# A change to a kernel

A Trainium2 kernel in raw Bass. Each change is traced through the code before it is run; then its result is given, and at the end why.

## The inputs

From the reference program:

~~~python
D_MODEL = 1024
BATCH = 1
SEQ = 512
DEPTH = 2
PLE_DIM = 256
EPS = 1e-6
BLOCK = 128
SB_HEADS = 8
SB_DIM = 64
SB_WIDTH = SB_HEADS * SB_DIM
HG_HEADS = 4
HG_DK = 128
HG_DV = 128
HG_QK = HG_HEADS * HG_DK
HG_V = HG_HEADS * HG_DV
HG_CHUNK = 64
AB_SPLITS = [SB_WIDTH] * 3 + [HG_QK] * 2 + [HG_V] * 2
AB_IN = sum(AB_SPLITS)
AB_OUT = SB_WIDTH + HG_V
SW_HEADS = 16
SW_KV_HEADS = 4
SW_DIM = 64
SW_GROUP = SW_HEADS // SW_KV_HEADS
WINDOW = 128
C_IN = (SW_HEADS + 2 * SW_KV_HEADS) * SW_DIM
C_OUT = SW_HEADS * SW_DIM
N_BUCKETS = 32
MAX_DISTANCE = 128
D_FF = 2816
CONV_W = 3
N_EVEN = (DEPTH + 1) // 2
N_ODD = DEPTH // 2
DEPTH_2 = 1
CHUNK = 64
Q_BLOCK = 128
DIFF_HEADS = 8
DIFF_DH = 64
DIFF_W = DIFF_HEADS * 2 * DIFF_DH
CH_HEADS = 8
CH_DH = 64
CH_W = CH_HEADS * CH_DH
CH_LEFT = 8
REL_CLIP = 128
PEER_HEADS = 8
PEER_NKEYS = 128
PEER_NEXP = PEER_NKEYS * PEER_NKEYS
PEER_DKEY = 128
PEER_TOPK = 16
PEER_BLOCK = 128
IN_COLS = sum(IN_SIZES)
_drawn_inputs = setup_inputs
def setup_inputs(seed=0):
    out = dict(first_inputs(seed))
    for name, value in second_inputs(seed + 1).items():
        if name != "x":
            out[name + "_2"] = value
    return out
def setup_inputs(seed=0):
    import zlib
    import numpy as np
    out = dict(_drawn_inputs(seed))
    spreads = {}
    factors = {'mix_norm': 3.307,
     'hg_out_norm': 5.742,
     'q_norm': 8.0,
     'k_norm': 8.0,
     'sinks': 8.0,
     'ffn_norm': 3.113,
     'ffn_conv_b': 3.078,
     'ple_norm': 8.0,
     'norm1_w_2': 6.333,
     'b_gate_2': 8.0,
     'diff_lq1_2': 8.0,
     'diff_lk1_2': 5.402,
     'diff_lq2_2': 4.599,
     'diff_lk2_2': 3.41,
     'diff_subln_w_2': 8.0,
     'chunk_rel_bias_2': 8.0,
     'norm2_w_2': 8.0,
     'peer_wq_2': 6.434,
     'peer_keys_2': 6.447,
     'peer_u_2': 7.09,
     'peer_v_2': 6.433,
     'final_norm_w_2': 2.782}
    for name, (base, spread) in spreads.items():
        noise = np.random.default_rng([zlib.crc32(name.encode()), seed]).standard_normal(out[name].shape)
        drawn = base * np.exp(spread * noise) if base else spread * noise
        out[name] = __import__('jax').numpy.asarray(drawn.astype(out[name].dtype))
    for name, factor in factors.items():
        out[name] = (out[name] * factor).astype(out[name].dtype)
    return out
~~~

## The kernel

This version passes the check below. Parts that the changes do not touch are left out, as marked.

~~~python
import math
from contextlib import ExitStack, contextmanager
import numpy as np
import concourse.bass as bass
import concourse.mybir as mybir
F32 = mybir.dt.float32
F32R = mybir.dt.float32r
U32 = mybir.dt.uint32
I32 = mybir.dt.int32
ACT = mybir.ActivationFunctionType
ALU = mybir.AluOpType
AX = mybir.AxisListType
P = 128
TOKENS = 512
BLOCKS = TOKENS // P
DENSE_BLOCKS = BLOCKS - 1
DENSE = DENSE_BLOCKS * P
D_MODEL = 1024
D_TILES = D_MODEL // P
# ... lines 20 to 31 left out
FF_TILES = 2816 // P
CONV = 3
PLE_TILES = 2
# ... lines 35 to 47 left out
    at, out = 0, {}
# ... lines 49 to 54 left out
def t5_bucket(distance):
    exact = BUCKETS // 2
    large = exact + (np.log(np.maximum(distance, exact) / exact) / math.log(MAX_DISTANCE / exact)
                     * (BUCKETS - exact)).astype(np.int32)
    return np.where(distance < exact, np.maximum(distance, 0), np.minimum(large, BUCKETS - 1))
def constants():
    row, col = np.arange(P)[:, None], np.arange(P)[None, :]
    c = {}
    c["ident"] = row == col
    c["ones"] = np.ones((P, P))
    c["neg_tri"] = np.where(row >= col, -1.0, 0.0)
    c["neg_ones"] = -np.ones((P, P))
    c["neg_mask"] = np.where(row >= col, NEG, 0.0)
    c["strict"] = row < col
    c["head_pair"] = (row // 64) == (col // 64)
    c["iota"] = np.broadcast_to(col, (P, P))
    y = np.arange(TOKENS)[None, :]
    c["distance"] = np.where((row < 64) & (y >= 448), 1e32, np.abs(row + 384 - y))
    levels = [((row // (2 * m)) == (col // (2 * m))) & (row % (2 * m) < m) & (col % (2 * m) >= m)
              for m in (64, 32, 16, 8, 4, 2, 1)]
    masks = np.concatenate(levels + [row == col], axis=1)
    c["slopes"] = np.broadcast_to(np.exp2(-8.0 * np.arange(1, 9) / DIFF_HEADS), (P, DIFF_HEADS))
    c["eps"] = np.full((P, 1), EPS)
    u = np.arange(2 * WINDOW + P - 1)[None, :]
    distance = 2 * WINDOW - 1 - u
    band = (distance >= 0) & (distance < WINDOW)
    buckets = np.where(row < BUCKETS, (t5_bucket(distance) == row) & band,
                       np.where((row == BUCKETS) & ~band, NEG, 0.0))
    resident = np.concatenate([np.broadcast_to(c[n], (P, w)).astype(np.float32)
                               for n, w in CONST_WIDTHS.items()], axis=1)
    return resident, masks.astype(np.float32), buckets.astype(np.float32)
# ... lines 86 to 106 left out
def over_slots(eng, first, count, step):
    rounds = count // UNROLL if count >= 2 * UNROLL else 0
    if rounds:
        with eng.Fori(0, rounds) as r:
            for j in range(UNROLL):
                step(j, r * UNROLL + j, (first + j) % RING, r * (UNROLL // RING) + (first + j) // RING)
    for j in range(UNROLL * rounds, count):
        step(j % UNROLL, j, (first + j) % RING, (first + j) // RING)
# ... lines 115 to 126 left out
class Core:
    def __init__(self, nc, ctx, dram):
# ... lines 129 to 138 left out
        self.banks = ctx.enter_context(nc.psum_tensor("banks", [P, 8, 512], F32))
# ... lines 140 to 146 left out
        self.filled = self.sem("dense_filled")
# ... lines 148 to 154 left out
    def sbuf(self, name, shape):
        return self.ctx.enter_context(self.nc.sbuf_tensor(name, shape, F32))
    @contextmanager
    def scope(self, at=None):
        before = self.pointer
# ... lines 160 to 162 left out
        self.pointer = before
    def take(self, columns, dtype=F32):
        self.named += 1
        at = self.arena + self.pointer
# ... lines 167 to 170 left out
    def reserve(self, name, count):
        before = self.counts.get(name, 0)
        self.counts[name] = before + count
        return before
    def sem(self, name):
        if self.period is None:
            return self.ctx.enter_context(self.nc.semaphore(name))
        self.period_sems.append(self.period.enter_context(self.nc.semaphore(name)))
        return self.period_sems[-1]
    def lasting(self, name):
        if name not in self.kept:
            self.kept[name] = self.ctx.enter_context(self.nc.semaphore(name))
        return self.kept[name]
    def sem_from_one(self, name):
        self.from_one.append(self.sem(name))
        return self.from_one[-1]
    def plan(self, periods):
        stages, before = [], []
        for make in periods:
            if len(before) == 2:
                before.pop(0)[0].close()
            self.period, self.period_sems, self.from_one = ExitStack(), [], []
            made = make()
            made.insert(0, Stage(tensor=self.opening(before[-1][1] if before else [], self.from_one), meet=False))
            before.append((self.period, self.period_sems))
            stages += made
        for period, _ in before:
# ... lines 198 to 201 left out
    def opening(cleared, from_one):
# ... lines 203 to 209 left out
        at, width = CONST_AT[name]
        return self.consts[:, at:at + width]
    def column(self, name, index=None):
        at, width = COLUMN_AT[name]
# ... lines 214 to 217 left out
        at = place * 2 * SLOT + n * P
# ... lines 219 to 226 left out
    def take_tiles(self, count):
        first = self.tiles
        self.tiles += count
        return first
# ... lines 231 to 236 left out
class Bank:
    def __init__(self, k, engine, event=None, index=None):
        self.k = k
        if index is None:
            index = k.next_bank
            k.next_bank = (index + 1) % 8
        self.memory = k.banks[:, index, :]
        self.before = k.users.get(index)
        k.fills += 1
        self.fill, self.free = k.fills, event
        if event is None:
            k.frees[engine] += 1
            self.free = k.freed[engine], k.frees[engine]
        k.users[index] = self
    def await_free(self, pe):
        if self.before is not None:
            pe.wait_ge(*self.before.free)
    def await_filled(self, eng):
        eng.wait_ge(self.k.filled, self.fill)
    def await_read(self, eng):
        eng.wait_ge(*self.free)
class Held:
    def __init__(self, k, index, free):
        self.memory, self.before, self.free = k.banks[:, index, :], k.users.get(index), free
        k.users[index] = self
    def await_free(self, pe):
        if self.before is not None:
            pe.wait_ge(*self.before.free)
# ... lines 265 to 276 left out
def accumulate(k, pe, bank, first, operand, ktiles, awaited):
    for kk in range(ktiles):
        if awaited:
            operand.await_tile(pe, kk)
        begun, last = split_product(k, bank.memory, weight(k, pe, first + kk), operand(kk), kk == 0, kk == ktiles - 1)
        if (first + kk) % SLOT_TILES == 0:
            k.release_previous(begun, (first + kk) // SLOT_TILES % RING)
    last.then_inc(k.filled, 1)
def accumulate_two(k, pe, banks, first, operand, begin):
    tiles = [(n, kk) for n in range(2) for kk in range(D_TILES - 1)] + [(n, D_TILES - 1) for n in range(2)]
    for n, kk in tiles:
        at = first + n * D_TILES + kk
# ... lines 289 to 297 left out
class Norm:
# ... lines 299 to 306 left out
    def reserve_sums(self):
        k = self.k
        self.sum_bank = Bank(k, "scalar")
        self.token_bank = Bank(k, "scalar") if self.by_token else None
        self.ready = k.reserve("inverted", 2 if self.by_token else 1) + 1
# ... lines 312 to 330 left out
    def tensor_sums(self, pe):
        k = self.k
        self.sum_bank.await_free(pe)
        pe.wait_ge(k.summed, self.summed + D_TILES - 1)
        k.nc.tensor.matmul(self.sum_bank.memory, k.const("ones"), self.total, start=True,
                           stop=True).then_inc(k.filled, 1)
        if self.by_token:
            self.token_bank.await_free(pe)
            for b in range(BLOCKS):
                mm = k.nc.tensor.matmul(self.token_bank.memory[:, b:b + 1], self.total[:, b * P:(b + 1) * P],
                                        k.const("ones")[:, 0:1], start=True, stop=True, skip_group_check=True)
            mm.then_inc(k.filled, 1)
# ... lines 343 to 359 left out
class Common:
    def __init__(self, k):
        self.work = [k.take(512) for _ in range(4)]
        self.rstd = k.take(512)
        self.embedding = k.take(PLE_TILES * 512)
        with k.scope(at=SMALL_AT):
            self.token_deviation, self.token_rstd = k.take(BLOCKS), k.take(BLOCKS)
        self.embedding_in = k.lasting("embedding_in")
def load_embedding(k, layer, common):
    def scalar(act):
        act.dma_start(common.embedding.rearrange("p (c t) -> p c t", c=PLE_TILES),
# ... lines 371 to 374 left out
    with k.scope(at=B_AT):
# ... lines 376 to 405 left out
def normed_heads(k, normed, tiles, evacuate, parts, width, value_of, meet=False):
    source = normed.out
    first = k.take_tiles(tiles * D_TILES)
    banks = [Bank(k, "vector") for _ in range(2)]
    normed.reserve_sums()
    banks += [Bank(k, "vector") for _ in range(tiles - 2)]
    span = width // P
    value_first = k.take_tiles(parts * D_TILES * span)
    value_banks = [[Bank(k, "scalar") for _ in range(BLOCKS)] for _ in range(parts)]
    group = SLOT_TILES // span
    def tensor(pe):
        accumulate_two(k, pe, banks[0:2], first, source, lambda n: banks[n].await_free(pe))
        normed.tensor_sums(pe)
        for n in range(2, tiles):
            banks[n].await_free(pe)
            accumulate(k, pe, banks[n], first + n * D_TILES, source, D_TILES, False)
# ... lines 422 to 451 left out
    stage.banks, stage.last_value = banks, value_banks[-1][-1]
    return stage
def residual_product(k, ktiles, source, normed, meet=False):
    first = k.take_tiles(D_TILES * ktiles)
    banks = [Bank(k, "vector") for _ in range(D_TILES)]
    normed.begin()
    def tensor(pe):
        for n in range(D_TILES):
            banks[n].await_free(pe)
            accumulate(k, pe, banks[n], first + n * ktiles, source, ktiles, n == 0 and isinstance(source, Operand))
# ... lines 462 to 474 left out
def feed_forward(k, layer, common, normed, after_norm):
# ... lines 476 to 478 left out
    first = k.take_tiles(2 * FF_TILES * D_TILES)
# ... lines 480 to 482 left out
    banks = []
    for s in range(FF_TILES):
        banks.append((Bank(k, "vector", (multiplied, pairs_before + s + 1)), Bank(k, "vector", (k.x_low, high_made + s + 1))))
        if s == 0:
            normed.reserve_sums()
    raw = [(common.work[2 * p], common.work[2 * p + 1]) for p in range(2)]
    def tensor(pe):
        accumulate_two(k, pe, banks[0], first, normed.out, lambda half: banks[0][half].await_free(pe))
        normed.tensor_sums(pe)
        for s in range(1, FF_TILES):
            for half in range(2):
                banks[s][half].await_free(pe)
                accumulate(k, pe, banks[s][half], first + (2 * s + half) * D_TILES, normed.out, D_TILES, False)
    def vector(dve):
# ... lines 497 to 516 left out
        def multiply(s):
            gate, up = banks[s]
            dve.wait_ge(silu_done, pairs_before + s + 1)
            dve.wait_ge(convolved, 4 * pairs_before + 4 * s + 4)
            v.tensor_tensor(up.memory, gate.memory, raw[s % 2][1], ALU.mult).then_inc(multiplied, 1)
        def low(s):
            gate, up = banks[s]
            dve.wait_ge(k.x_high, high_made + s + 1)
            v.tensor_tensor(act_in.low(s), up.memory, act_in.high(s).bitcast(F32), ALU.subtract).then_inc(k.x_low, 1)
        normed.vector_invert(dve)
        for s in range(FF_TILES + 2):
            if s < FF_TILES:
                scale(s)
            if 1 <= s <= FF_TILES:
                multiply(s - 1)
            if s < FF_TILES:
                convolve(s)
            if s >= 2:
                low(s - 2)
    def scalar(act):
        a = k.nc.scalar
        normed.scalar_root(act)
        def tap(s):
            for half in range(2):
                act.wait_ge(scaled, 2 * pairs_before + 2 * s + half + 1)
                if s >= 2:
                    act.wait_ge(multiplied, pairs_before + s - 1)
                a.activation(raw[s % 2][half], banks[s][half].memory, ACT.Identity,
                             bias=k.column(bias, s + half * FF_TILES),
                             scale=k.column(taps, s + (4 * FF_TILES + half * FF_TILES))).then_inc(tapped, 1)
        def silu(s):
            act.wait_ge(convolved, 4 * pairs_before + 4 * s + 4)
            a.activation(banks[s][0].memory, raw[s % 2][0], ACT.Silu).then_inc(silu_done, 1)
        def high(s):
            act.wait_ge(multiplied, pairs_before + s + 1)
            a.activation(act_in.high(s), banks[s][1].memory, ACT.Copy).then_inc(k.x_high, 1)
        for s in range(FF_TILES + 1):
            if s < FF_TILES:
                tap(s)
            if s >= 1:
                high(s - 1)
            if s < FF_TILES:
                silu(s)
    return [Stage(tensor, vector, scalar, meet=False),
            residual_product(k, FF_TILES, act_in, after_norm)]
def layer_embedding(k, layer, common, normed, after_norm):
    source = common.embedding
    split = Operand(k, k.take(2 * PLE_TILES * TOKENS, F32R), PLE_TILES)
    scaled, gated, mixed = (k.lasting("ple_" + s) for s in ("scaled", "gated", "mixed"))
    before = layer * D_TILES
# ... lines 567 to 589 stand in the diff
            dve.wait_ge(k.x_high, split.made_before + n + 1)
            v.tensor_tensor(split.low(n), cut(source, n * 512, 512), split.high(n).bitcast(F32),
                            ALU.subtract).then_inc(k.x_low, 1)
        normed.vector_invert(dve)
        for n in range(D_TILES):
            gate, embedding = banks[n]
            gate.await_filled(dve)
            v.tensor_tensor(gate.memory, gate.memory, normed.rstd, ALU.mult).then_inc(scaled, 1)
            if after_norm is not None and n >= 1:
                after_norm.vector_tile(dve, n - 1)
            gate.await_read(dve)
            embedding.await_filled(dve)
            v.tensor_tensor(embedding.memory, embedding.memory, gates[n % 2], ALU.mult).then_inc(mixed, 1)
            dve.wait_ge(mixed, before + n + 1)
            h = cut(k.h, n * 512, 512)
            v.tensor_tensor(h, embedding.memory, h, ALU.add).then_inc(k.freed["vector"], 1)
        if after_norm is not None:
            after_norm.vector_tile(dve, D_TILES - 1)
    def scalar(act):
        a = k.nc.scalar
        act.wait_ge(common.embedding_in, 16 * (layer + 1))
        for n in range(PLE_TILES):
            a.activation(split.high(n), cut(source, n * 512, 512), ACT.Copy).then_inc(k.x_high, 1)
        normed.scalar_root(act)
        for n in range(D_TILES):
            gate, embedding = banks[n]
            act.wait_ge(scaled, before + n + 1)
            if n >= 2:
                act.wait_ge(mixed, before + n - 1)
            a.activation(gates[n % 2], gate.memory, ACT.Sigmoid).then_inc(gated, 1)
            if after_norm is not None and n >= 1:
                banks[n - 1][1].await_read(act)
                after_norm.scalar_tile(act, n - 1)
        if after_norm is not None:
            banks[D_TILES - 1][1].await_read(act)
            after_norm.scalar_tile(act, D_TILES - 1)
    return Stage(tensor, vector, scalar, meet=after_norm is None)
class BiasRows:
    STORES = 2
    def __init__(self, k):
        self.k = k
        with k.scope(at=X_AT + 16 * KB):
# ... lines 632 to 634 left out
    def reserve(self):
        self.bank = Bank(self.k, "vector")
# ... lines 637 to 673 left out
def opening_layer(k, common, hn, after_norm):
# ... lines 675 to 678 left out
    normed = Norm(k, "mix0", hn, common, by_token=True)
# ... lines 680 to 684 left out
    with k.scope(at=X_AT):
        values_b, values_a = units(BLOCKS), units(BLOCKS)
        part, softplus, behind_0, behind_1, odd_queries = (k.take(n) for n in (1280, 1280, 256, 128, 512))
    with k.scope(at=B_AT):
        queries_a, keys_a, queries_b, keep, decay, forget = (units(4) for _ in range(6))
        k_turned, to_end, from_start, states = units(4)
    gathered, gated, squares, silu_gate = k_turned, to_end, from_start, decay
    difference, scores = forget[0:2], forget[2:4]
    q_part, k_part = common.work[0:2], common.work[2:4]
    with k.scope(at=B_AT):
        stick_high, head_low, head_high, stick_low = (units(4, F32R) for _ in range(4))
    masks, weights = common.embedding, part
    with k.scope(at=SMALL_AT + 64):
        columns = Columns(k, 40)
    zero, one, inverse, share, lower, rest, chunk_decay, sums, factor = (columns(4) for _ in range(9))
# ... lines 700 to 705 left out
    (lower_made, sigmoids, adjusted, logged_f, scanned, silu_q, cleared,
     subtracted, exped, parts, crossed, merged, turned_k, k_copied, decayed, updated, states_made, attended, squared,
     sized, rooted, inverted_o, gathered_up, turned_out, gated_up, silu_g) = (k.sem("head_" + s) for s in (
         "lower_made", "sigmoids", "adjusted", "logged", "scanned", "silu_q", "cleared", "subtracted", "exped", "parts",
         "crossed", "merged", "turned_k", "k_copied", "decayed", "updated", "states", "attended", "squared", "sized",
         "rooted", "inverted", "gathered", "turned_out", "gated", "silu_g"))
# ... lines 712 to 717 left out
    first = k.take_tiles(10 * D_TILES)
    made = [Bank(k, "vector") for _ in range(3)]
    normed.reserve_sums()
    rows.reserve()
    made += [Bank(k, "vector") for _ in range(7)]
    value_first = k.take_tiles(2 * D_TILES * BLOCKS)
    value_banks = [[Bank(k, "scalar", index=n) for n in (0, 1, 5, 6)] for _ in range(2)]
    dense_first = k.take_tiles(10 * D_TILES)
    dense = [Bank(k, "vector", index=n % 2) for n in range(10)]
    dense_place = [("gate", 0), ("query", 1), ("key", 1), ("gate", 1), ("query", 2), ("key", 2), ("gate", 2),
                   ("query", 3), ("key", 3), ("gate", 3)]
# ... lines 729 to 731 left out
    for t, count in enumerate(counts):
        for n in range(max(given, 0) // D_TILES, min((given + count) // D_TILES, 10)):
            dense_ticks.setdefault(t, []).append(n)
# ... lines 735 to 753 left out
    for t in range(LAST + 1):
        for kind, i, level in cross_uses(t):
            use_of[kind, i, level] = len(use_free)
            use_free.append({"level": (merged, cross_number(i, level) + 1), "turn": (k_copied, i + 1),
# ... lines 758 to 764 left out
    out_product = [Bank(k, "vector") for _ in range(D_TILES)]
# ... lines 766 to 769 left out
        at = BAND_AT[j]
# ... lines 771 to 773 left out
    def split(ap, m):
# ... lines 775 to 780 left out
    def tensor(pe):
# ... lines 782 to 925 left out
        def opening(n):
            made[n].await_free(pe)
            accumulate(k, pe, made[n], first + n * D_TILES, source, D_TILES, False)
        def opening_part(n, kks):
            for kk in kks:
                at = first + n * D_TILES + kk
# ... lines 932 to 938 left out
        for kk in range(D_TILES):
            source.await_tile(pe, kk)
            for n in range(2):
                at = first + 2 * kk + n
# ... lines 943 to 947 left out
        opening(2)
# ... lines 949 to 954 left out
        for n in range(4, 10):
            opening(n)
# ... lines 957 to 982 left out
    def vector(dve):
# ... lines 984 to 988 left out
        def lower_bounds():
# ... lines 990 to 998 left out
            v_.tensor_scalar(rest, lower, -1.0, 1.0, ALU.mult, ALU.add).then_inc(lower_made, 1)
            dve.wait_ge(lower_made, 5)
        def adjust(n):
            dve.wait_ge(sigmoids, 1 + 2 * n + 2)
            v_.tensor_scalar(forget[n], forget[n], rest[:, n:n + 1], lower[:, n:n + 1], ALU.mult,
                             ALU.add).then_inc(adjusted, 1)
            v_.tensor_scalar(keep[n], keep[n], rest[:, n:n + 1], None, ALU.mult).then_inc(adjusted, 1)
# ... lines 1006 to 1011 left out
        def subtract(i, level):
# ... lines 1013 to 1023 left out
            before, behind = split(b, m)
            meet = before[:, :, m - 1:m].broadcast_to([P, TOKENS // (2 * m), m])
            d_before, d_behind = split(d, m)
            v_.tensor_tensor(d_before, meet, before, ALU.subtract)
            v_.tensor_tensor(d_behind, behind, meet, ALU.subtract).then_inc(subtracted, 1)
        def multiply(i, level):
# ... lines 1030 to 1033 left out
            v_.tensor_tensor(split(q_part[level % 2], m)[1], split(queries_b[i], m)[1], split(d, m)[1],
                             ALU.mult).then_inc(parts, 1)
            v_.tensor_tensor(split(k_part[level % 2], m)[0], split(keep[i], m)[0], split(d, m)[0],
# ... lines 1037 to 1073 left out
        def gate(i):
            dve.wait_ge(turned_out, i + 1)
            dve.wait_ge(silu_g, i + 1)
            v_.scalar_tensor_tensor(out=gated, in0=out_bank.memory, scalar=k.column("hg_norm", 0), in1=silu_gate[i],
                                    op0=ALU.mult, op1=ALU.mult).then_inc(gated_up, 1)
        def head_low_part(i):
            dve.wait_ge(k.x_high, mixed.made_before + 2 * i + 1)
            dve.wait_ge(scored, 6 * i + 6)
            v_.tensor_tensor(mixed.low(2 * i), gated, mixed.high(2 * i).bitcast(F32), ALU.subtract).then_inc(k.x_low, 1)
# ... lines 1083 to 1111 left out
        def evacuate_dense(n):
            kind, i = dense_place[n]
            if kind == "gate":
# ... lines 1115 to 1146 left out
        for t in range(LAST + 1):
# ... lines 1148 to 1161 left out
            for i, u in active:
# ... lines 1163 to 1166 left out
                if u == 13:
                    gate(i)
# ... lines 1169 to 1184 left out
    def scalar(act):
# ... lines 1186 to 1217 left out
        def head_high_part(i):
            act.wait_ge(gated_up, i + 1)
            a.activation(mixed.high(2 * i), gated, ACT.Copy).then_inc(k.x_high, 1)
# ... lines 1221 to 1302 left out
        self.memory, self.at = k.take(count), 0
# ... lines 1304 to 1306 left out
def window_layer(k, common, normed, after_norm):
    STEPS, LAST, PAIRS, BAND = 32, 35, SW_HEADS // 2, 2 * P + 1
    with k.scope(at=X_AT):
# ... lines 1310 to 1313 left out
    with k.scope(at=0):
        probs = [k.take(2 * BAND) for _ in range(3)]
    with k.scope(at=B_AT):
# ... lines 1317 to 1319 left out
    with k.scope(at=B_AT):
# ... lines 1321 to 1323 left out
    with k.scope(at=SMALL_AT + 64):
# ... lines 1325 to 1330 left out
    table_in = [k.lasting(f"window_table_in_{n}") for n in ("first", "second", "rest")]
    source = normed.out
    first = k.take_tiles(4 * D_TILES)
    value_first = k.take_tiles(2 * D_TILES)
    made, sums, value_banks = [Bank(k, "vector") for _ in range(2)], [], []
    normed.reserve_sums()
    made.append(Bank(k, "vector"))
    sums += [Bank(k, "scalar") for _ in range(2)]
    made.append(Bank(k, "vector"))
    sums.append(Bank(k, "scalar"))
    value_banks.append(Bank(k, "scalar"))
    sums.append(Bank(k, "scalar"))
    value_banks += [Bank(k, "scalar") for _ in range(BLOCKS - 1)]
    dense_first = k.take_tiles((PAIRS - 2) * D_TILES)
    dense = [Bank(k, "vector", index=n % 2) for n in range(PAIRS - 2)]
    turn_uses, turn_free = {}, []
    for t in range(LAST + 1):
        if 2 <= t <= STEPS + 1:
            turn_uses["probs", t - 2] = len(turn_free)
            turn_free.append((copied, t - 1))
        if t % 4 == 0 and 2 <= t // 4 + 1 < PAIRS:
            turn_uses["sums", t // 4 + 1] = len(turn_free)
            turn_free.append((rooted, t // 4))
# ... lines 1354 to 1358 left out
    out_product = [Bank(k, "vector") for _ in range(D_TILES)]
# ... lines 1360 to 1372 left out
    def tensor(pe):
# ... lines 1374 to 1380 left out
        def opening_product(n):
            made[n].await_free(pe)
            accumulate(k, pe, made[n], first + n * D_TILES, source, D_TILES, False)
# ... lines 1384 to 1473 left out
        accumulate_two(k, pe, made[0:2], first, source, lambda n: made[n].await_free(pe))
# ... lines 1475 to 1680 left out
def branches(k, common, normed, after_norm):
    DIFF_STEPS, STEPS, LAST = 32, 48, 53
    with k.scope(at=X_AT):
# ... lines 1684 to 1691 left out
    with k.scope(at=X_AT):
# ... lines 1693 to 1697 left out
    with k.scope(at=gate_at):
        merged_high = k.take(8 * 512, F32R)
    with k.scope(at=low_at):
        merged = Operand(k, merged_high, 8, k.take(8 * 512, F32R))
    with k.scope(at=SMALL_AT + 64):
        columns = Columns(k, 67)
    even, odd = common.work[0:3], [common.work[3], odd_buffer]
    turned = [cut(common.embedding, n * 512, 512) for n in range(2)] + [third_turned]
# ... lines 1706 to 1709 left out
    gates = common.work[0:2]
# ... lines 1711 to 1724 left out
    dense = [Bank(k, "vector", index=n % 2) for n in range(24)]
# ... lines 1726 to 1736 left out
    for t in range(LAST + 1):
        if 1 <= t <= STEPS:
            for f in range(of_step(t - 1)):
                turn_uses[t - 1, f] = len(turn_free)
                turn_free.append((copied, turn_number(t - 1, f) + 1))
        if t >= 8 and t % 4 == 0:
# ... lines 1743 to 1745 left out
            turn_free.append((k.x_low, made))
# ... lines 1747 to 1751 left out
    last = [(Bank(k, "vector"), Bank(k, None, (gated_c, n + 1)), Bank(k, None, (k.x_low, merged.made_before + n + 1)))
            for n in range(D_TILES)]
    out_first = k.take_tiles(8 * D_TILES)
    out_product = [Bank(k, "vector") for _ in range(D_TILES)]
# ... lines 1756 to 1765 left out
        at = t // 4 % 2 * 8 + (f * 4 + t % 4 if t < DIFF_STEPS else t % 4 * 2 + f)
# ... lines 1767 to 1771 left out
    def tensor(pe):
# ... lines 1773 to 1830 left out
        def products():
# ... lines 1832 to 1836 left out
            for n in range(D_TILES):
                at = last_first + n * 20
                for bank, operand, ktiles in zip(last[n], (out_d, normed.out, out_c), (8, 8, 4)):
                    bank.await_free(pe)
                    for kk in range(ktiles):
                        if n == 0 and operand is not normed.out:
                            operand.await_tile(pe, kk)
                        partial(bank, at, operand, ktiles, kk)
                        yield
                    at += ktiles
        def partial(bank, first, operand, ktiles, kk):
            begun, done = split_product(k, bank.memory, weight(k, pe, first + kk), operand(kk), kk == 0,
                                        kk == ktiles - 1)
            if (first + kk) % SLOT_TILES == 0:
                k.release_previous(begun, (first + kk) // SLOT_TILES % RING)
            if kk == ktiles - 1:
# ... lines 1853 to 1877 left out
        for n in range(D_TILES):
            out_product[n].await_free(pe)
            accumulate(k, pe, out_product[n], out_first + n * D_TILES, merged, D_TILES, n == 0)
    def vector(dve):
# ... lines 1882 to 1900 left out
        def mask(pair):
            dve.wait_ge(table_in[pair % 2], 16 * (pair // 2 + 1))
            both = cut(table, pair % 2 * 1024, 1024).rearrange("p (h n) -> p h n", h=2)
            v.memset(both[0:64, :, 448:512], -NEG).then_inc(masked, 1)
# ... lines 1905 to 1929 left out
        def size(group):
            dve.wait_ge(squared, group + 1)
            at = slice(group % 2 * 4, group % 2 * 4 + 4)
            first = totals(group, 0, 4)
            v.tensor_reduce(squares_sum[:, at], gathered[group % 2].rearrange("p (c n) -> p c n", c=4), AX.X,
                            ALU.add).then_inc(sized, 1)
            v.scalar_tensor_tensor(out=spread[:, at], in0=first, scalar=EPS, in1=first, op0=ALU.mult,
# ... lines 1937 to 1988 left out
        for n in range(D_TILES):
            of_d, gate, of_c = last[n]
            raw = cut(gate_raw, n * 512, 512)
            gate.await_filled(dve)
            v.tensor_tensor(gate.memory, gate.memory, common.rstd, ALU.mult).then_inc(scaled_c, 1)
# ... lines 1994 to 2000 left out
            v.tensor_tensor(of_c.memory, of_c.memory, gates[n % 2], ALU.mult).then_inc(second_done, 1)
# ... lines 2002 to 2012 left out
    def scalar(act):
# ... lines 2014 to 2080 left out
        for n in range(D_TILES):
# ... lines 2082 to 2084 left out
            a.activation(gates[n % 2], last[n][1].memory, ACT.Sigmoid, bias=k.column("b_gate", 8 + n)).then_inc(gated_c, 1)
# ... lines 2086 to 2095 left out
def expert_layer(k, common, normed):
    SLOTS, UNITS = PEER_KEYS // 2, 2 * PEER_KEYS
    BATCH, DEPTH, PORTION, GROUP, GROUPS_KEPT = 4, 4, 32, 4, 3
# ... lines 2099 to 2130 left out
    with k.scope(at=HN_AT):
        hn = Operand(k, k.take(2 * D_TILES * TOKENS, F32R), D_TILES)
    key_table = common.embedding
    with k.scope(at=X_AT):
        scores = [k.take(lists * P), k.take(lists * P)]
        sums = [k.take(PEER_HEADS * TOPK * TOPK) for _ in range(2)]
    with k.scope(at=B_AT):
# ... lines 2138 to 2148 left out
    with k.scope(at=X_AT):
        staging = [k.take(PEER_KEYS * PORTION) for _ in range(2)]
    with k.scope(at=scratch_at):
# ... lines 2152 to 2156 left out
    with k.scope(at=X_AT):
        gates, kept = [k.take(GROUP * DENSE) for _ in range(2)], [k.take(GROUP * DENSE) for _ in range(2)]
        assert k.pointer <= B_AT
    with k.scope(at=scratch_at):
        gates.insert(1, k.take(GROUP * DENSE))
        kept.insert(1, k.take(GROUP * DENSE))
        assert k.pointer <= scratch_at + 16 * KB
    with k.scope(at=B_AT):
        operand = k.take(2 * 4 * DENSE, F32R)
    with k.scope(at=B_AT):
        of_block = [k.take(D_MODEL) for _ in range(BLOCKS)]
    with k.scope(at=HN_AT):
        parts = [k.take(D_MODEL) for _ in range(2 * BLOCKS)]
    with k.scope(at=HN_AT):
        gain_row, results, last_result = k.take(D_MODEL), [k.take(D_MODEL) for _ in range(2)], k.take(D_MODEL)
    with k.scope(at=HN_AT + 16 * KB):
# ... lines 2173 to 2185 left out
    gated = [cut(x, 0, DENSE) for x in common.work[2:4]]
# ... lines 2187 to 2208 left out
    for i in range(ROWS):
        if i < DOTS:
            homes.append(ASKED[i % (6 if i < 18 else 7 if i < PICKED_AT + 8 else 8 if i < 128 else len(ALWAYS))])
        elif i < TAIL_FREE:
            homes.append(APPLIED[(i - DOTS) % len(APPLIED)])
        else:
            homes.append(LATE[(i - TAIL_FREE) % len(LATE)])
    uses, before = [], []
    for i, home in enumerate(homes):
        uses.append(homes[:i + 1].count(home))
        before.append(max([j for j in range(i) if homes[j] == home], default=None))
# ... lines 2220 to 2241 left out
    for n in range(D_TILES):
        query_banks.append(Bank(k, "vector"))
        if n == 1:
            normed.reserve_sums()
# ... lines 2246 to 2252 left out
    hidden_banks = [Bank(k, None, (activated, n + 1), index=3 + n % 3) for n in range(PEER_KEYS)]
# ... lines 2254 to 2280 left out
    def load_gates(eng, group, count):
        place, j = group % GROUPS_KEPT, keys_of(group)
        eng.dma_start(cut(gates[place], 0, count * GROUP * PORTION).rearrange("p (c n) -> p c n", c=count),
                      k.dram["routing"].rearrange("c p j t -> p c (j t)")[
                          :, 0:count, j * PORTION:(j + GROUP) * PORTION]).then_inc(group_in[place], 16)
    def load_last_portion(eng, group):
        place, j, c = group % GROUPS_KEPT, keys_of(group), portions - 1
        eng.dma_start(cut(gates[place], c * GROUP * PORTION, GROUP * PORTION),
# ... lines 2289 to 2315 left out
        at = slot - first_slot - SLOTS
# ... lines 2317 to 2327 left out
    def tensor(pe):
# ... lines 2329 to 2420 left out
        for n in range(2, D_TILES):
            query_banks[n].await_free(pe)
            accumulate(k, pe, query_banks[n], query_first + n * D_TILES, normed.out, D_TILES, False)
# ... lines 2424 to 2496 left out
    def vector(dve):
# ... lines 2498 to 2629 left out
        def one_hot(g):
            if g >= DEPTH:
                dve.wait_ge(made, g - DEPTH + 1)
            both = [P, 2, BATCH, P]
            v.tensor_tensor(hots[g % DEPTH].rearrange("p (s t n) -> p s t n", s=2, t=BATCH),
                            iota.unsqueeze(1).unsqueeze(1).broadcast_to(both),
                            turned[:, 0:2 * DENSE].rearrange("p (s t) -> p s t", s=2)[
                                :, :, g * BATCH:(g + 1) * BATCH].unsqueeze(3).broadcast_to(both),
# ... lines 2638 to 2643 left out
        def gate(e):
# ... lines 2645 to 2656 left out
            gate4 = gates[place].rearrange("p (c j t) -> p c j t", c=portions, j=GROUP)
            v.tensor_tensor(gated[e % 2].rearrange("p (c t) -> p c t", c=portions),
                            hidden_part.rearrange("p (c t) -> p c t", c=portions),
                            gate4[:, :, e % GROUP, :], ALU.mult).then_inc(multiplied, 1)
        def gated_low(e):
            dve.wait_ge(high_made, e + 1)
            v.tensor_tensor(operand_low(e % 4), gated[e % 2], operand_high(e % 4).bitcast(F32),
# ... lines 2664 to 2694 left out
        for e in range(PEER_KEYS):
            gate(e)
# ... lines 2697 to 2730 left out
    def scalar(act):
# ... lines 2732 to 2835 left out
        for e in range(PEER_KEYS):
# ... lines 2837 to 2847 left out
            a.activation(operand_high(e % 4), gated[e % 2], ACT.Copy).then_inc(high_made, 1)
# ... lines 2849 to 2887 left out
    def pool_part(pool):
        issued = [0]
        def fetch(i):
# ... lines 2891 to 2900 left out
            if before[i] is not None:
                pool.wait_ge(eaten, before[i] + 1)
# ... lines 2903 to 2909 left out
            k.nc.gpsimd.indirect_dma_start(
                gathered[home], None, table,
                bass.IndirectOffsetOnAxis(ap=of[:, j:j + 1].bitcast(U32), axis=0)).then_inc(row_in[home], 16)
# ... lines 2913 to 2938 left out
    for r in range(BLOCKS):
        first_steps.append(first_steps[-1] + (21 if ORDER[r] == DENSE_BLOCKS else 20))
    return [Stage(tensor, vector, scalar)]
def load_inputs(k):
# ... lines 2943 to 2946 left out
    rest = gain_at + gain_width
    def load_part(eng, n):
        at, count = PARTS[n]
# ... lines 2950 to 2953 left out
    def load_constants(sp):
        sp.dma_start(cut(k.columns, rest, COLUMN_N - rest), cut(k.dram["columns"], rest, COLUMN_N - rest)).then_inc(columns_in, 16)
# ... lines 2956 to 2959 left out
        for part, (at, _) in enumerate(PARTS):
# ... lines 2961 to 2967 left out
def program(nc, dram):
    ctx = ExitStack()
    with ctx:
        k = Core(nc, ctx, dram)
        with k.scope(at=0):
            common = Common(k)
        with k.scope(at=X_AT):
            x = k.take(2 * D_TILES * TOKENS, F32R)
        with k.scope(at=HN_AT):
# ... lines 2977 to 3031 left out
        def _(pool):
            def split(place, turn, by_piece=False):
# ... lines 3034 to 3044 left out
                    pool.wait_ge(k.high_made, turn * (RING * PIECES) + (place * PIECES + n + 1))
                    k.nc.gpsimd.tensor_tensor(cut(low, n * PIECE, PIECE), cut(raw, n * PIECE, PIECE),
                                              cut(high, n * PIECE, PIECE).bitcast(F32),
                                              ALU.subtract).then_inc(k.weights_ready[place], 1)
                ahead = 0
                if by_piece:
                    for n in range(2):
                        pool.wait_ge(k.piece_in[n], 16)
                        make_high(n)
                        make_low(n)
                    pool.wait_ge(k.raw_in[place], 16)
                    ahead = 2
                make_high(ahead)
                for n in range(ahead + 1, PIECES):
                    make_high(n)
                    make_low(n - 1)
                make_low(PIECES - 1)
            for place in range(RING):
                split(place, 0, by_piece=place == 0)
            with pool.Fori(1, k.hidden_first // RING) as turn:
                for place in range(RING):
                    split(place, turn)
            k.expert_pool(pool)
        @block.tensor
        def _(pe):
            for place in range(RING - 1):
                pe.sem_inc(k.weights_used[place], 1)
            run(pe, "tensor")
        @block.vector
        def _(dve):
            run(dve, "vector")
        @block.scalar
        def _(act):
            run(act, "scalar")
    return k
def weight_stream(a):
    def feature(w, ktiles):
        k_in, n_out = w.shape
        t = w.reshape(ktiles, P, n_out // P, P).transpose(2, 0, 1, 3).reshape(-1, P, P)
        return t
    def paired(w):
        t = feature(w, D_TILES).reshape(2, FF_TILES, D_TILES, P, P)
        return t.transpose(1, 0, 2, 3, 4).reshape(-1, P, P)
# ... lines 3088 to 3095 stand in the diff
    tiles = [fb[0:2].transpose(1, 0, 2, 3), fb[2:], qb, qa[0:1], ka[0:1]]
    tiles = [t.reshape(-1, P, P) for t in tiles] + [by_token(parts[n]) for n in (5, 2)]
    for n in range(3):
        tiles += [gb[n], qa[n + 1], ka[n + 1]]
    out_rows = a["ab_w_out"][0].reshape(2, 4, P, D_MODEL)[::-1].transpose(1, 0, 2, 3).reshape(D_MODEL, D_MODEL)
    first_out = feature(out_rows, 8).reshape(8, 8, P, P)
    tiles += [gb[3], first_out[:4, 0:6].reshape(-1, P, P), first_out[:4, 6], first_out[:4, 7],
              first_out[4:].reshape(-1, P, P)]
    def layer_rest(i):
        return [paired(a["ffn_up"][i]), feature(a["ffn_down"][i], FF_TILES),
                alternating(a["ple_gate"][i], a["ple_proj"][i])]
    tiles += layer_rest(0)
    window_out = feature(a["c_w_out"][0], 8).reshape(8, 8, P, P)
    tiles += [feature(c[:, 1024:1280], 8), feature(c[:, 0:256], 8), by_token(c[:, 1280:1536]), feature(c[:, 256:1024], 8)]
    tiles += [window_out[:2, 0:5].reshape(-1, P, P), window_out[:2, 5], window_out[2:4, 0:6].reshape(-1, P, P), window_out[:4, 6], window_out[4, 0:7], window_out[:4, 7],
              window_out[4, 7:8], window_out[5:].reshape(-1, P, P)]
    tiles += layer_rest(1)
    qd, kd, vd, qc, kc, vc, gd, gc = np.split(w2, np.cumsum([1024] * 3 + [512] * 3 + [1024] * 2)[:-1], axis=1)
    def woven(*parts):
        return np.concatenate([feature(w, t).reshape(-1, t, P, P) for w, t in parts], axis=1).reshape(-1, P, P)
    tiles += [woven((qd[:, 0:512], 8), (kd[:, 0:512], 8))]
    tiles += [by_token(w) for w in (vd[:, 0:512], vd[:, 512:1024], vc)]
    tiles += [woven((qd[:, 512:1024], 8), (kd[:, 512:1024], 8)), woven((qc, 8), (kc, 8)), feature(gd, 8)]
    tiles += [woven((a["w_branch_diff_2"][0], 8), (gc, 8), (a["w_branch_chunk_2"][0], 4))]
    tiles += [feature(a["w_out_2"][0], 8), feature(a["peer_wq_2"][0], 8)]
    u = a["peer_u_2"][0].reshape(P, P, D_TILES, P).transpose(1, 2, 3, 0)
    v = a["peer_v_2"][0].reshape(P, P, D_TILES, P).transpose(1, 2, 0, 3)
    v = np.roll(v, 4, axis=0)
    tiles += [u.reshape(-1, P, P), v.reshape(-1, P, P)]
    stream = np.concatenate(tiles)
    return np.ascontiguousarray(stream.reshape(-1, SLOT_TILES, P, P).transpose(0, 2, 1, 3)).reshape(-1, P, SLOT)
def column_array(a):
    def down(v):
        return v.reshape(-1, P).T
    def rows(v):
        return np.broadcast_to(v.reshape(1, -1), (P, v.size))
    c = {}
    for i in range(2):
        c[f"mix{i}"], c[f"ffn{i}"], c[f"ple{i}"] = (down(a[n][i]) for n in ("mix_norm", "ffn_norm", "ple_norm"))
        c[f"conv{i}"], c[f"conv_b{i}"] = down(a["ffn_conv"][i]), down(a["ffn_conv_b"][i])
    c["norm1"], c["norm2"] = down(a["norm1_w_2"][0]), down(a["norm2_w_2"][0])
    c["hg_norm"], c["subln"], c["lb"] = down(a["hg_out_norm"][0]), down(a["diff_subln_w_2"][0]), down(a["hg_lb_logits"][0])
    c["q_norm"], c["k_norm"] = (np.concatenate([a[n][0]] * 2)[:, None] for n in ("q_norm", "k_norm"))
    c["b_gate"], c["sinks"] = down(a["b_gate_2"][0]), rows(a["sinks"][0])
    c["lambdas"] = rows(np.concatenate([a[n][0] for n in ("diff_lq1_2", "diff_lk1_2", "diff_lq2_2", "diff_lk2_2")]))
    c["rel_bias"] = np.repeat(np.concatenate([a["rel_bias"], np.ones((P - BUCKETS, SW_HEADS), np.float32)]),
                              P // SW_HEADS, axis=1)
    out = np.concatenate([c[n] for n in COLUMN_WIDTHS], axis=1)
    assert out.shape == (P, COLUMN_N)
    return np.ascontiguousarray(out)
def feature_major(x, tiles):
    return np.ascontiguousarray(x.reshape(TOKENS, tiles, P).transpose(2, 1, 0)).reshape(P, tiles * TOKENS)
def host_arrays(a):
    keys = a["peer_keys_2"][0].transpose(1, 3, 0, 2).reshape(P, PEER_HEADS * PEER_KEYS)
    table = np.ascontiguousarray(a["chunk_rel_bias_2"][0][:, ::-1])
    resident, masks, buckets = constants()
    return {"x": feature_major(a["x"][0], D_TILES), "consts": resident, "masks": masks, "buckets": buckets, "columns": column_array(a),
            "weights": weight_stream(a), "final_row": np.ascontiguousarray(np.broadcast_to(a["final_norm_w_2"], (P, D_MODEL))),
            "peer_keys": np.ascontiguousarray(keys),
            "peer_u": np.ascontiguousarray(a["peer_u_2"][0]), "peer_v": np.ascontiguousarray(a["peer_v_2"][0]),
            "p": np.stack([feature_major(a["p"][i, 0], PLE_TILES).reshape(P, PLE_TILES, TOKENS) for i in range(2)]),
# ... lines 3157 to 3165 left out
def kernel(**inputs):
    import concourse.bacc as bacc
    from concourse.bass_utils import run_bass_kernel_spmd
    arrays = host_arrays({n: np.asarray(v) for n, v in inputs.items()})
# ... lines 3170 to 3173 left out
    return out.reshape(1, TOKENS, D_MODEL)
~~~

## The check

Each version is built for the chip and then run in the instruction-level simulator with its race detector on. The run must end, and the outputs must be finite and agree with the reference within bounds. A version can fail by a data race, a semaphore race, a deadlock, NaN or inf, wrong values, a read of memory that it has not written, or a refusal by the build. The simulator fills memory that was never written with NaN and refuses most reads of bytes that still belong to an earlier tile.

## Change 1, to the kernel above

~~~diff
--- before.py
+++ after.py
@@ -567,23 +567,30 @@
     gates = [k.take(512) for _ in range(2)]
     ktiles = D_TILES + PLE_TILES
     first = k.take_tiles(D_TILES * ktiles)
-    banks = []
-    for n in range(D_TILES):
-        gate = Bank(k, "scalar", (gated, before + n + 1))
-        if n == 0:
-            normed.reserve_sums()
-        banks.append((gate, Bank(k, "vector")))
+    def gate_bank(n):
+        return Bank(k, "scalar", (gated, before + n + 1))
+    opening = [gate_bank(0)]
+    normed.reserve_sums()
+    opening.append(gate_bank(1))
+    banks = [(gate, Bank(k, "vector")) for gate in opening]
+    banks += [(gate_bank(n), Bank(k, "vector")) for n in range(2, D_TILES)]
     if after_norm is not None:
         after_norm.begin()
     def tensor(pe):
-        for n in range(D_TILES):
-            gate, embedding = banks[n]
-            gate.await_free(pe)
-            accumulate(k, pe, gate, first + n * ktiles, normed.out, D_TILES, n == 0)
-            if n == 0:
-                normed.tensor_sums(pe)
-            embedding.await_free(pe)
-            accumulate(k, pe, embedding, first + n * ktiles + D_TILES, split, PLE_TILES, n == 0)
+        def gate_product(n, at):
+            banks[n][0].await_free(pe)
+            accumulate(k, pe, banks[n][0], first + at, normed.out, D_TILES, n == 0)
+        def embedding_product(n, at):
+            banks[n][1].await_free(pe)
+            accumulate(k, pe, banks[n][1], first + at, split, PLE_TILES, n == 0)
+        gate_product(0, 0)
+        normed.tensor_sums(pe)
+        gate_product(1, D_TILES)
+        embedding_product(0, 2 * D_TILES)
+        embedding_product(1, 2 * D_TILES + PLE_TILES)
+        for n in range(2, D_TILES):
+            gate_product(n, n * ktiles)
+            embedding_product(n, n * ktiles + D_TILES)
     def vector(dve):
         v = k.nc.vector
         for n in range(PLE_TILES):
@@ -3088,8 +3095,9 @@
     def by_token(w):
         return w.reshape(D_TILES, P, -1, P).transpose(0, 2, 1, 3).reshape(-1, P, P)
     def alternating(gate, mix):
-        both = [feature(w, t).reshape(D_TILES, t, P, P) for w, t in ((gate, D_TILES), (mix, PLE_TILES))]
-        return np.concatenate(both, axis=1).reshape(-1, P, P)
+        gates, mixes = (feature(w, t).reshape(D_TILES, t, P, P) for w, t in ((gate, D_TILES), (mix, PLE_TILES)))
+        rest = np.concatenate([gates[2:], mixes[2:]], axis=1)
+        return np.concatenate([x.reshape(-1, P, P) for x in (gates[:2], mixes[:2], rest)])
     ab, c, w2 = a["ab_w_in"][0], a["c_w_in"][0], a["w_in_2"][0]
     parts = [ab[:, n * 512:(n + 1) * 512] for n in range(7)]
     qa, ka, qb, fb, gb = (feature(parts[n], 8).reshape(4, 8, P, P) for n in (0, 1, 3, 4, 6))
~~~

### Trace

1. The diff, in order.
 - Bank list of `layer_embedding`: the construction order becomes gate 0, the norm's sums, gate 1, embedding 0, embedding 1, then gate and embedding in pairs for n = 2..7. It touches PSUM bank indices, `k.fills`, `k.frees` and `k.users`.
 - `tensor(pe)`: the matmul order becomes gate 0, sums, gate 1, embedding 0, embedding 1, then pairs. Weight offsets are passed as `at`.
 - `alternating` on the host: the tile order of the `ple_gate`/`ple_proj` part of the weight stream.
 - The vector and scalar programs, the semaphores and the SBUF buffers are unchanged.

2. Fill numbers. Does each `await_filled` still name the right increment? `Bank.__init__` does `k.fills += 1; self.fill = k.fills`, and `accumulate` ends with `last.then_inc(k.filled, 1)`, so construction order must equal PE order. Let F be the count before the stage and take a norm with one sum bank.
 - Construction: `opening = [gate_bank(0)]` gets F+1, `normed.reserve_sums()` gets F+2, `opening.append(gate_bank(1))` gets F+3. The comprehension over `opening` gives e0 = F+4 and e1 = F+5. The second comprehension evaluates each tuple left to right: g2 = F+6, e2 = F+7, and so on to g7 = F+16, e7 = F+17.
 - PE: `gate_product(0, 0)` is F+1, `tensor_sums` is F+2, `gate_product(1, D_TILES)` is F+3, the two embedding products are F+4 and F+5, and the loop gives g2 = F+6 up to e7 = F+17.
 - The sequences are equal. With `by_token`, both sides shift by one more. The Trainium skill says that MATMULs start and complete in program order, so the counts are met in that order.

3. Free counts. `gate_bank(n)` passes the event `(gated, before + n + 1)`, so it does not touch `k.frees`. The embedding banks are made in order e0..e7 with engine "vector". DVE increments once per n, in order, by `v.tensor_tensor(h, embedding.memory, h, ALU.add).then_inc(k.freed["vector"], 1)`. The sum bank takes a "scalar" count at its old place among the scalar counts. All free values therefore remain as the engines produce them.

4. PSUM banks. Let b be the rotating index at entry. New layout: g0 = b, sum = b+1, g1 = b+2, e0 = b+3, e1 = b+4, g2 = b+5, e2 = b+6, g3 = b+7, e3 = b, g4 = b+1, e4 = b+2, g5 = b+3, e5 = b+4, g6 = b+5, e6 = b+6, g7 = b+7, e7 = b. Compared with the old order, only g1 and e0 exchange places; from e1 on the positions are equal, so the index and the last users left to the next layer are the same.
 - Could e4 overwrite b+2 while g1 is still used? Its `before` is g1, free at `gated >= before+2`. That is the increment of the Sigmoid that reads g1; ACT issues it only after `scaled` reached before+2, so the DVE in-place multiply has ended too. Closed.
 - Could g5 overwrite b+3 while e0 is used? Its `before` is e0, freed by the final add of DVE's n = 0, which follows `dve.wait_ge(mixed, before + n + 1)`. Closed.
 - On entry, g1 and e0 find in `k.users` whatever used b+2 and b+3 last, and `await_free` is called before each product. No product skips its `await_free`.

5. Accumulation flags. Each product opens with `kk == 0` and closes with `kk == ktiles - 1` in its own 2 KiB bank. The skill says that `first_mm` clears bits only over the bank and quadrants written; no two groups here share a live bank.

6. Operand readiness. Does gate 1, with awaited false, read an unwritten tile of `normed.out`? `gate_product(0, 0)` passes `n == 0` as true and calls `operand.await_tile(pe, kk)` for all eight tiles before it, on the same PE queue. Embedding 1 follows embedding 0, which awaited both tiles of `split`. No read moved ahead of its wait: g1 comes after g0, and e1 after e0.

7. Weight tiles, device side. `ktiles` = 10. g0 reads first+0..7; g1 with `at` 8 reads first+8..15; e0 with `at` 16 reads first+16, 17; e1 with `at` 18 reads first+18, 19; g2 starts at 20 and e2 at 28; middle trip n = 5 reads 50..57 and 58, 59; last trip n = 7 reads 70..77 and 78, 79. Each tile 0..79 is read once, in ascending order. The test `(first + kk) % SLOT_TILES == 0` therefore meets each slot start once and in order, and `release_previous` follows the last use of the earlier slot.

8. Weight tiles, host side. `feature` returns output tile major, then k-tile. `gates` is (8, 8, P, P) and `mixes` is (8, 2, P, P). The generator has two members for two names. `gates[:2]` gives 16 tiles: gate 0's eight, then gate 1's eight. `mixes[:2]` gives 4: embedding 0's two, then embedding 1's two. `rest` joins (6, 8, P, P) and (6, 2, P, P) on axis 1 to (6, 10, P, P), i.e. eight gate tiles then two mix tiles for each n = 2..7. The total is 16 + 4 + 60 = 80, as `take_tiles(D_TILES * ktiles)` reserves, and position for position it equals step 7. Both layers go through `layer_rest`, so both get the new order.

9. Progress. Can PE now block on something DVE can only do later?
 - `tensor_sums` stands directly after g0 as before, so `normed.vector_invert(dve)` is still fed. DVE makes the two `split` lows before `vector_invert`, from ACT's highs, which ACT issues before `normed.scalar_root(act)`; e0 therefore gets its tiles.
 - DVE n = 0 needs F+1, then `gated`, then e0 at F+4. Producing F+4 needs g1 first; g1 waits only for b+2's earlier user and its weights, not for any n = 0 result.
 - First wait inside the stage's own banks: e3 on b needs `gated >= before+1`, which needs g0 and the sums. g4 needs the sum bank freed. e4 needs `gated` for g1, whose scale is DVE's n = 1 after n = 0, with e0 long filled. g5 needs e0's add; e5 needs e1's add; e1 was filled before any of these. g7 needs g3's Sigmoid and e7 needs e3's add; both have all their inputs earlier in PE order. No cycle.

10. SBUF hazards. Does any writer depend on the old, later time of a PE read? DVE's `after_norm.vector_tile(dve, 0)` comes at n = 1, after n = 0 waited for F+4 and n = 1 for F+3. PE has by then finished g0, g1 and e0, the same set as before. From e1 on the fill numbers agree with the old ones, so no later write is let loose earlier. `gates[n % 2]` keeps its `mixed` waits. The body of `Norm` is left out, but neither its calls nor the fills they follow change in effect.

11. Names. `opening` in `layer_embedding` is a local list, not the method of `Core`. `gates` in `alternating` is local to the host function. `gate_product` and `embedding_product` read `banks`, which is complete when `tensor` runs. No new operand appears on any engine.

12. Weighing. No fault was found. The riskiest new accesses are gate 1's unawaited product directly after the sums, closed by the eight `await_tile` calls of `gate_product(0, 0)`, and the reordered weight tiles, closed by the match of steps 7 and 8. The forecast is that the version runs to the end with the same values.

Verdict before the run: it passes the check (chance of passing: 96 in 100).

### Result

The version passed the check. It also gave the right result on a Trainium2 chip.

## Why change 1 passed

A near version failed with a data race:

~~~text
PsumBankConflict: PSUM bank conflict (core 0): DVE READ(banks) and the earlier PE WRITE(banks) both use PSUM bank 7, partitions 0-31, and nothing orders them: the earlier instruction is PE instruction #2874 and engine DVE is only synchronized with PE instructions through #2868.
Prior Instruction I-5961 :  PE Matmult out=[dt.float32@banks_set+3584:[[4096, 128], [1, 512]]] in=[dt.float32r@memory_85_133_set+1536:[[2048, 128], [1, 512]], dt.float32r@weights_split_set+128:[[8192, 128], [1, 128]]] start_tensor_calc=False stop_tensor_calc=True tile_size=(128, 128) tile_position=(0, 0)  update:S[dense_filled]++1
[cut]
~~~

From that version to this one:

~~~diff
--- before.py
+++ after.py
@@ -568,10 +568,11 @@
     ktiles = D_TILES + PLE_TILES
     first = k.take_tiles(D_TILES * ktiles)
-    banks = []
-    for n in range(D_TILES):
-        gate = Bank(k, "scalar", (gated, before + n + 1))
-        if n == 0:
-            normed.reserve_sums()
-        banks.append((gate, Bank(k, "vector")))
+    def gate_bank(n):
+        return Bank(k, "scalar", (gated, before + n + 1))
+    opening = [gate_bank(0)]
+    normed.reserve_sums()
+    opening.append(gate_bank(1))
+    banks = [(gate, Bank(k, "vector")) for gate in opening]
+    banks += [(gate_bank(n), Bank(k, "vector")) for n in range(2, D_TILES)]
     if after_norm is not None:
         after_norm.begin()
~~~

The easiest place to break was the pairing of fill numbers with banks. `Bank.__init__` numbers fills in construction order (`self.fill = k.fills`), while `accumulate` raises `k.filled` in PE order, so the two orders must agree. That rule comes from the code.

Here `opening.append(gate_bank(1))` gives g1 = F+3, and the comprehension gives e0 = F+4 and e1 = F+5. PE fills g0, sums, g1, e0, e1 in that order.

The near version kept the old construction loop, which numbers e0 F+3 and g1 F+4. With PE issuing g1 before e0, `embedding.await_filled(dve)` at n = 0 was met by g1's increment. DVE could then read e0's bank while its products were still being written.

The message fits. The PE write lies at `banks_set+3584`, which is bank 3584/512 = 7. Its moving operand has a 2048-element row, the size of `2 * PLE_TILES * TOKENS`, so it is a `split` product. DVE is synchronized only through #2868, six instructions before #2874. Likely #2868 ends g1 and the six are e0's two k-tiles at three matmuls each; the body of `split_product` is not printed. The printed part of the message names a DVE read but not its instruction, likely the multiply of `embedding.memory` by `gates[n % 2]`.

The trace in hindsight. The forecast was right. Step 2 decided it: it recounted construction and PE order and found F+1 to F+17 equal, which is the property the near version lacked. Step 4's bank layout also recounts correctly, with only g1 and e0 exchanging b+2 and b+3. Steps 7 and 8 agree on 80 tiles. Step 5 rests on `split_product`, whose body is left out, and step 10 on the left-out body of `Norm`. The pass settles both doubts for the simulator, and the reported chip run separately gave the right result.

To carry over. When the PE product order changes in a kernel whose fill numbers are given out at bank construction, check that the constructions, the norm's sum bank among them, stand in the new order of the `k.filled` increments.
